# A change to a kernel

A Trainium2 kernel in raw Bass. Each change is traced through the code before it is run; then its result is given, and at the end why.

## The inputs

From the reference program:

~~~python
D_MODEL = 1024
BATCH = 1
SEQ = 1024
DEPTH = 1
D_MIX = D_MODEL
D_POOL = D_MIX // 2
POOL_WINDOWS = (2, 4, 8, 16)
N_POOL_GROUPS = len(POOL_WINDOWS)
POOL_GROUP = D_POOL // N_POOL_GROUPS
HEAD_DIM = 64
D_ATTN = D_MIX - D_POOL
N_HEADS = D_ATTN // HEAD_DIM
N_KV_HEADS = 2
GQA_GROUP = N_HEADS // N_KV_HEADS
D_KV = N_KV_HEADS * HEAD_DIM
WINDOW = 128
BLOCK = 128
IN_WIDTHS = (D_POOL, D_POOL, D_ATTN, D_KV, D_KV, D_ATTN)
D_IN = sum(IN_WIDTHS)
EPS = 1e-6
NEG_INF = -1e30
CHUNK = 64
Q_BLOCK = 128
H_FOX = 8
H_CHK = 8
W_FOX = H_FOX * HEAD_DIM
W_CHK = H_CHK * HEAD_DIM
LEFT_CHUNKS = 8
MAX_REL = 128
N_REL = 2 * MAX_REL + 1
N_BRANCH = 2
D_FF = 4 * D_MODEL
NEG = -1e30
N_IN = 3 * W_FOX + H_FOX + 3 * W_CHK + N_BRANCH * D_MODEL
SPLITS = tuple(np.cumsum([W_FOX, W_FOX, W_FOX, H_FOX, W_CHK, W_CHK, W_CHK]).tolist())
_drawn_inputs = setup_inputs
def setup_inputs(seed=0):
    out = dict(first_inputs(seed))
    for name, value in second_inputs(seed + 1).items():
        if name != "x":
            out[name + "_2"] = value
    return out
def setup_inputs(seed=0):
    import zlib
    import numpy as np
    out = dict(_drawn_inputs(seed))
    spreads = {}
    factors = {'attn_sinks': 5.432,
     'norm1_2': 8.0,
     'rel_bias_2': 3.264,
     'norm2_2': 3.597,
     'final_norm_2': 2.673}
    for name, (base, spread) in spreads.items():
        noise = np.random.default_rng([zlib.crc32(name.encode()), seed]).standard_normal(out[name].shape)
        drawn = base * np.exp(spread * noise) if base else spread * noise
        out[name] = __import__('jax').numpy.asarray(drawn.astype(out[name].dtype))
    for name, factor in factors.items():
        out[name] = (out[name] * factor).astype(out[name].dtype)
    return out
~~~

## The kernel

This version passes the check below. Parts that the changes do not touch are left out, as marked.

~~~python
from contextlib import ExitStack
import concourse.bass as bass
from concourse import mybir
F32 = mybir.dt.float32
F32R = mybir.dt.float32r
BF16 = mybir.dt.bfloat16
ALU = mybir.AluOpType
FN = mybir.ActivationFunctionType
AX = mybir.AxisListType
P = 128
S = 1024
D = 1024
# ... lines 13 to 28 left out
        self.at, self.total, self.emitting = {None: (None, 0)}, {}, False
# ... lines 30 to 44 left out
    def then_inc(self, sem, key, by=1):
        self.lane.book.note(sem, by, key)
        if self.inst is not None:
            self.inst.then_inc(sem.handle, by)
class Lane:
    def __init__(self, engine, book):
        self.engine, self.book, self.seen = engine, book, {}
    def wait_ge(self, sem, value):
        if sem is not None and self.seen.get(sem.name, 0) < value:
            self.seen[sem.name] = value
            self.engine.wait_ge(sem.handle, value)
# ... lines 56 to 61 left out
    def activation(self, o, a, fn, scale=1.0, bias=0.0, acc=None):
        if acc is None:
            return self.send(lambda e: e.activation(o, a, fn, bias=bias, scale=scale))
        return self.send(lambda e: e.activation(o, a, fn, bias=bias, scale=scale, accum_out=acc))
    def tensor_tensor(self, o, a, b, op):
        return self.send(lambda e: e.tensor_tensor(out=o, in0=a, in1=b, op=op))
# ... lines 68 to 71 left out
    def scalar_tensor_tensor(self, o, a, s, b, op0, op1):
        return self.send(lambda e: e.scalar_tensor_tensor(out=o, in0=a, scalar=s, in1=b, op0=op0, op1=op1))
# ... lines 74 to 96 left out
        self.name, self.loads, self.size, self.form, self.home, self.after = name, loads, size, form, home, after
        self.at = 0
class Ring:
    def __init__(self, units, rooms, note):
        self.units, self.next, self.note = units, 0, note
        self.free = [(r, None) for r in rooms]
        self.reached = {}
    def prepare(self, place, most=2):
# ... lines 105 to 124 left out
        self.bank, self.room, self.room_free, self.prepared, self.ended = {}, {}, {}, {}, {}
        self.sg, self.sg_free, self.sg_n = {}, {}, 0
# ... lines 127 to 130 left out
        self.n, self.step, self.i, self.keys = n, step, i, keys
# ... lines 132 to 144 left out
        self.slot = self.normed = None
        self.turned, self.applied = [], []
# ... lines 147 to 150 left out
        turn = Turn()
# ... lines 152 to 194 left out
class Memory:
# ... lines 196 to 216 left out
        self.stage = sb("stage", [P, 3, 1024], F32)
# ... lines 218 to 221 left out
        self.banks = [ctx.enter_context(nc.psum_tensor(f"b{i}", [P, 512], F32))[:] for i in range(8)]
# ... lines 223 to 228 left out
        self.p_dense, self.p_s, self.p_t, self.p_v = for_tensor
        self.a_w, self.a_ev, self.a_exp, self.a_hi = [sem(n) for n in ("a_w", "a_ev", "a_exp", "a_hi")]
        self.v_w, self.v_ev, self.v_sm, self.v_lo, self.v_o = [sem(n) for n in ("v_w", "v_ev", "v_sm", "v_lo", "v_o")]
        self.g_const, self.g_r, self.g_b = [sem(n) for n in ("g_const", "g_r", "g_b")]
# ... lines 233 to 242 left out
        self.X, self.Y = hl(self.XR), hl(self.YR)
# ... lines 244 to 250 left out
        self.rel, self.ext = YF[0:8, 12288:12545], YF[0:8, 13312:14080]
# ... lines 252 to 255 left out
        self.vT1 = WF[:, 1536:2048]
        self.sg = [WF[:, 4608 + i * 512:5120 + i * 512] for i in range(3)]
        self.pt1 = [WR[:, 2048 + i * 1024:3072 + i * 1024].rearrange("p (l c) -> p l c", l=2) for i in range(2)]
        self.e1 = [WF[:, i * 512:(i + 1) * 512] for i in range(3)]
        self.och1, self.tmp1 = WF[:, 4096:4352], WF[:, 4352:4608]
# ... lines 261 to 268 left out
        self.pt2 = [WR[:, 2816 + i * 1024:3840 + i * 1024].rearrange("p (l c) -> p l c", l=2) for i in range(4)]
        self.bias2 = [WF[:, 6912 + i * 1024:7936 + i * 1024] for i in range(2)]
        self.och2 = [WF[:, 8960 + i * 256:9216 + i * 256] for i in range(2)]
        self.tmp2, self.vT2 = WF[:, 9472:9728], WF[:, 9728:10240]
# ... lines 273 to 290 left out
        self.rooms = [self.ring_t[:, i, :] for i in range(3)]
        self.more = [YR[:, 8192 + i * 2048:10240 + i * 2048] for i in range(4)]
    def pair_rooms(self, n):
        base = (n % 2) * 8192
# ... lines 295 to 369 left out
def f32(ap):
    return ap.bitcast(F32)
# ... lines 372 to 379 left out
def half(h):
    return slice(h * 512, h * 512 + 512)
def block(t):
    return slice(t * P, t * P + P)
FIRST_STEPS, FIRST_QUOTA, SWA_QUOTA, SWA_TAIL = 10, 7, 4.5, 2
# ... lines 385 to 390 stand in the diff
def att_quota(slot):
    keys_of = band if slot.step.pair < 4 else causal
    total = 2 * sum(len(keys_of(i)) for i in range(NT))
    quanta = ATT_QUOTA if slot.step.pair < 7 else LAST_QUOTA
    return quanta * (len(slot.keys) + FIXED_KEYS) / (total + 16 * FIXED_KEYS)
def tensor_program(pe, m, at, note, units, swa, att):
    freed = [None] * 8
# ... lines 398 to 402 left out
    turn_count = [0]
# ... lines 404 to 406 left out
    place = ["in"]
    def turn_rows(stage, t, h, banks):
        for part in range(2):
# ... lines 410 to 413 left out
            pe.wait_ge(*at[freed[b]])
            for j in range(4):
                sent = pe.transpose(m.banks[b][:, block(j)], h[:, block(4 * part + j)], m.identf[:])
            sent.then_inc(m.p_t, ("turned", stage, t, part))
# ... lines 418 to 427 left out
        freed[b] = ("v", n, h)
# ... lines 429 to 432 left out
    def dense(name, acts, ready, h, banks, ks=range(KT), sub=""):
# ... lines 434 to 449 left out
        freed[b] = ("free", name + sub, h)
# ... lines 451 to 458 left out
        note.sg[name, h] = i
        note.sg_free[name, h] = note.sg_free.get(i)
        n = int(name[2])
        note.sg_free[i] = ("ogated", 8 * n + 4 * h + 3) if name[0] == "a" else ("mixed", POOL_ORDER.index(n), h)
# ... lines 463 to 470 left out
        freed[c] = ("gain0", c)
# ... lines 472 to 475 left out
    place[0] = ("first", 0)
    run(dense("k", m.X, x_ready[0], 0, (0, 1, 7)), {3: lambda: turn_rows("in", 4, m.ht[0], early),
                                                   7: lambda: turn_rows("in", 5, m.ht[1], early)})
    place[0] = ("first", 1)
    run(dense("v", m.X, x_ready[0], 0, (0, 1, 7)), {3: lambda: turn_rows("in", 6, m.ht[2], early),
                                                   7: lambda: turn_rows("in", 7, m.ht[3], early)})
    place[0] = ("first", 2)
# ... lines 483 to 489 left out
    def swa_fill():
# ... lines 491 to 494 left out
        for n in dense("ag0", m.X, x_ready[1], 1, (0, 1)):
            if n == 2:
                turn_v("s", m.vT1, 1)
            yield n
# ... lines 499 to 506 stand in the diff
        pe.wait_ge(*at["normed", stage, step.n])
        pe.wait_ge(*at[freed[b]])
        blocks = step.groups[g][0]
        for i, which in enumerate(blocks):
            sent = pe.transpose(m.banks[b][:, block(i)], e_block(step, which), m.identf[:])
        sent.then_inc(m.p_t, ("pturned", stage, step.n, g))
        note.bank["pturned", stage, step.n, g] = b
        note.room["pt", stage, step.n, g] = r
# ... lines 515 to 526 stand in the diff
            for l in range(2):
                sent = pe.matmul(m.banks[b][:, base + oc:base + oc + width], v_of(key), r[:, l, c0:c0 + width],
                                 g == 0 and i == 0 and l == 0, g == len(step.groups) - 1 and i == len(every) - 1 and l == 1)
        sent.then_inc(m.p_v, ("prod", stage, step.n, g))
        note.bank["o", stage, step.n] = b
    place[0] = ("swa", -1, 0)
# ... lines 533 to 535 left out
    out_at = [0]
    for t, turn in enumerate(swa):
        quota = SWA_TAIL if turn.slot is None else FIRST_QUOTA if t < 4 else SWA_QUOTA
        if turn.slot is not None:
# ... lines 540 to 543 left out
            pe.wait_ge(*at["free", f"q{p}", i // 4])
            b = SCORE_BANKS[s.n % 2]
            pe.wait_ge(*at[freed[b]])
# ... lines 547 to 553 left out
            freed[b] = ("top", "swa", s.n)
        place[0] = ("swa", t, 0)
        take(steps, credit, FILL[0] * quota)
        for step, g in turn.turned:
            def e_block(step, which):
                key, j = which
# ... lines 560 to 566 stand in the diff
            i, kv = step.n % 8, step.n // 16
            if i % 2 == 0:
# ... lines 569 to 575 stand in the diff
        take(steps, credit, FILL[2] * quota)
    place[0] = ("swa", len(swa), 0)
    run(steps)
    ring.reached["swa_done"] = [("normed", "swa", 31), ("prod", "swa", 31, 0), ("pturned", "swa", 31, 0), ("olow", "swa", 31)]
    def pool_mix(n):
        w = note.room["pw"][:, 0:1024].rearrange("p (l g d) -> p l g d", l=2, d=P)
        g = POOL_ORDER[n]
        for h in range(2):
# ... lines 584 to 587 left out
            pe.wait_ge(*at[freed[b]])
# ... lines 589 to 599 left out
        place[0] = ("pool", n, 2)
        run(dense(f"pg{g}", m.X, x_ready[0], 0, DENSE_BANKS), {4: lambda: pool_mix(n - 1)})
        place[0] = ("pool", n, 3)
# ... lines 603 to 646 left out
        place[0] = ("c", 0, i)
# ... lines 648 to 663 left out
        freed[b] = ("faT", h)
# ... lines 665 to 673 left out
        freed[b] = "faz"
# ... lines 675 to 684 left out
        freed[b] = "c columns"
    def turn_c():
# ... lines 687 to 689 left out
        pe.wait_ge(*at[freed[b]])
        pe.transpose(m.banks[b][0:64, 0:128], m.fw[1].rearrange("p h t -> p (h t)"), m.identf[:]).then_inc(m.p_t, "c turned")
        note.bank["c turned"] = b
        freed[b] = "c rows"
    place[0] = ("c", 1, 0)
    run(dense("v20", m.Y, h2_ready[1], 1, (0, 1)), {1: turn_fa, 4: lambda: turn_v(0, m.vT2, 0)})
    place[0] = ("c", 1, 1)
    run(dense("k20", m.Y, h2_ready[1], 1, (0, 1)), {4: lambda: turn_v(0, m.vT2, 1), 6: sum_forget})
    place[0] = ("c", 1, 2)
    run(dense("q20", m.Y, h2_ready[1], 1, (0, 1)), {2: turn_c})
    def att_fill():
        names = [f"{x}2{n}" for n in range(1, 8) for x in "kqv"] + ["gb0", "ga0", "gb1"]
        valued = None
        for name in names:
            for h in range(2):
                for step in dense(name, m.Y, h2_ready[h], h, (0, 1)):
                    if valued is not None and step == 3:
# ... lines 707 to 711 left out
    place[0] = ("att", -1, 0)
# ... lines 713 to 719 stand in the diff
            s = turn.slot
            n, j = s.step.pair, s.step.head
            quota = att_quota(s)
            q, k, _ = m.pair_rooms(n)
            for h in range(2):
                pe.wait_ge(*at["free", f"q2{n}", h])
                pe.wait_ge(*at["kdup", f"k2{n}", h])
            for x, ks in enumerate(s.parts):
                b = SCORE_BANKS[score_count[0] % 2]
                score_count[0] += 1
                pe.wait_ge(*at[freed[b]])
# ... lines 731 to 742 left out
        place[0] = ("att", t, 0)
        take(steps, credit, FILL[0] * quota)
        for step, g in turn.turned:
            def e_block(step, which):
                key, jj = which
                keys_of = band if step.pair < 4 else causal
# ... lines 749 to 772 stand in the diff
                                 ("oadd", "att", 63), ("ostored", 62), ("ostored", 63)]
    ring.prepare(("att", len(att), 1), 2)
    def gate(name):
        for h in range(2):
            group(name, m.Y, h2_ready[h], h)
# ... lines 778 to 785 left out
        place[0] = ("br", i, 2)
# ... lines 787 to 809 left out
        place[0] = ("up", 0, j, 0)
# ... lines 811 to 817 left out
        place[0] = ("up", 0, j, 1)
        run(dense(f"up0{j}", m.X, h3_ready[1], 1, (0, 1)))
    for c in range(8):
# ... lines 821 to 825 left out
        for t in range(NT):
            pair = DOWN_BANKS[t % 3]
# ... lines 828 to 849 left out
def scalar_program(act, m, at, note, units, swa, att):
    def split_high(place):
        for u in note.prepared.get(place, ()):
            room = note.room[u.name]
            hi, _ = parts_of(u, room)
            act.wait_ge(*at["staged", u.name])
            for key in note.room_free[u.name]:
                act.wait_ge(*at[key])
            act.activation(hi, staged(m, u), FN.Copy).then_inc(m.a_w, ("high", u.name))
    def turned_high(stage, t, dst, parts=(0, 1)):
        for part in parts:
            b = note.bank["turned", stage, t, part]
            view = dst[:, part * 8192:(part + 1) * 8192].rearrange("p (k l t) -> p k l t", k=4, l=2)
            act.wait_ge(*at["turned", stage, t, part])
            act.activation(view[:, :, 0, block(t)], m.banks[b].rearrange("p (k t) -> p k t", k=4), FN.Copy).then_inc(
                m.a_hi, ("ht high", stage, t, part))
    def evac_k(name, dst, h, room_free):
        b = note.bank[name, h]
        act.wait_ge(*at["dense", name, h])
        act.wait_ge(*at[room_free])
# ... lines 870 to 872 left out
        sent.then_inc(m.a_ev, ("k high", name, h))
    def evac_q(name, dst, h, room_free):
        b = note.bank[name, h]
        act.wait_ge(*at["dense", name, h])
        act.wait_ge(*at[room_free])
        for j in range(2):
# ... lines 879 to 889 stand in the diff
        act.wait_ge(*at[room_free])
        act.activation(dst[:, 4 * h:4 * h + 4, :, 0, :], m.banks[b].rearrange("p (t h c) -> p t h c", t=4, h=2),
                       FN.Copy).then_inc(m.a_hi, ("v high", n, h))
    def p_high(stage, step, g, rooms):
        b, r = note.bank["pturned", stage, step.n, g], rooms[note.room["pt", stage, step.n, g]]
        w = len(step.groups[g][0]) * P
        act.wait_ge(*at["pturned", stage, step.n, g])
        act.wait_ge(*at[note.room_free["pt", stage, step.n, g]])
        act.activation(r[:, 0, 0:w], m.banks[b][:, 0:w], FN.Copy).then_inc(m.a_hi, ("p high", stage, step.n, g))
    def square(stage, t, h, r, free):
        slot = {"in": 0, "c": 2, "f": 3}[stage]
        act.wait_ge(*at[("post", "out2", t) if stage == "f" else ("x row", stage, t)])
        act.wait_ge(*at[free])
        act.activation(h, r, FN.Square, acc=m.ssq[:, slot, t, 0:1]).then_inc(m.a_ev, ("square", stage, t))
    square("in", 0, m.ht[0], m.xt[0], None)
    for c in range(2):
        act.wait_ge(*at["gain", c])
        act.activation(m.gain0[:, half(c)], m.banks[c], FN.Copy).then_inc(m.a_ev, ("gain0", c))
# ... lines 908 to 917 left out
    split_high("v and q0 first")
    square("in", 6, m.ht[2], m.xt[6], ("turned", "in", 2, 1))
    square("in", 7, m.ht[3], m.xt[0], ("turned", "in", 3, 1))
    turned_high("in", 4, m.XR)
    turned_high("in", 5, m.XR)
    evac_k("k", m.k1, 0, None)
# ... lines 924 to 930 stand in the diff
    split_high(("first", 2))
    def swa_ended(place):
        for what in note.ended.get(place, ()):
            kind, name, h = what
            if kind == "vturned":
                v_high("s", h, m.v1, None)
# ... lines 937 to 943 stand in the diff
            elif name[0] == "u":
# ... lines 945 to 951 stand in the diff
        act.wait_ge(*at[note.sg_free[name, h]])
        act.activation(m.sg[i], m.banks[note.bank[name, h]], FN.Tanh, scale=0.5).then_inc(m.a_ev, ("tanh", name, h))
    def evac_u(n, g, h):
        act.wait_ge(*at["dense", f"u{g}", h])
        act.wait_ge(*at["top", "swa", 15 if n == 0 else 31])
        act.wait_ge(*at["pool mean", n - 2] if n > 1 else (None, 0))
# ... lines 958 to 963 stand in the diff
            n = P * len(s.keys)
            stats = m.st[:, s.n % 4, :, :]
            act.wait_ge(*at["shift", "swa", s.n])
            for j in range(2):
                e = m.e1[s.n % 3][:, j * 256:j * 256 + n]
# ... lines 969 to 983 stand in the diff
                b = note.bank["o", "swa", step.n]
# ... lines 985 to 987 left out
                act.wait_ge(*at["oadd", "swa", step.n - 2] if step.n > 1 else (None, 0))
# ... lines 989 to 998 stand in the diff
        act.wait_ge(*at["mix", n - 1, 1] if n else (None, 0))
        act.activation(m.pooled[:, 0, :], m.SS[(g + 1) % 2], FN.Copy).then_inc(m.a_hi, ("pooled high", n))
    def mixed_high(n, h):
        act.wait_ge(*at["mixed", n, h])
        act.activation(m.Y[POOL_SLOT[n]][:, 0, half(h)], m.ptmp[h], FN.Copy).then_inc(m.a_hi, ("mhigh", n, h))
    split_high(("pool", 0, 0))
# ... lines 1005 to 1020 left out
    def post_y(t):
# ... lines 1022 to 1024 left out
        if t > 3:
            act.wait_ge(*at["turned", "c", t - 4, 1])
# ... lines 1027 to 1077 left out
    act.activation(az, az, FN.Exp, scale=-1.0).then_inc(m.a_ev, "fz exp")
# ... lines 1079 to 1085 left out
    act.activation(az.rearrange("p h t -> p (h t)"), m.banks[note.bank["forget summed"]][:, 0:64], FN.Copy,
                   scale=-1.0).then_inc(m.a_ev, "c columns")
    evac_k("k20", k2, 1, wo_done)
    split_high(("c", 1, 1))
    act.wait_ge(*at["c turned"])
    act.activation(m.crows, m.banks[note.bank["c turned"]][0:64, 0:128], FN.Copy).then_inc(m.a_ev, "c rows")
    evac_q("q20", q2, 1, wo_done)
    split_high(("c", 1, 2))
    def att_ended(place):
        for what in note.ended.get(place, ()):
            kind, name, h = what
            if kind == "vturned":
                v_high(name, h, m.pair_rooms(name)[2], ("prod", "att", 8 * name - 9, last_group(0)) if name > 1 else wo_done)
            elif name[0] == "g":
                evac_th(name, h)
            else:
                n = int(name[2])
                q, k, v = m.pair_rooms(n)
                scored = ("score", "att", 16 * n - 17, 0) if n > 1 else wo_done
                if name[0] == "k":
                    evac_k(name, k, h, scored)
                elif name[0] == "q":
# ... lines 1108 to 1114 stand in the diff
        act.wait_ge(*at["dense", name, h])
# ... lines 1116 to 1124 left out
        act.activation(dst[:, half(h)], m.banks[note.bank[name, h]], FN.Tanh, scale=0.5).then_inc(
            m.a_ev, ("free", name, h))
    act.wait_ge(*at["turned", "c", 7, 1])
    act.wait_ge(*at["c stored"])
# ... lines 1129 to 1134 stand in the diff
            stats = m.st[:, s.n % 4, :, :]
# ... lines 1136 to 1159 stand in the diff
    def br_gate(name):
# ... lines 1161 to 1264 left out
    step = s.step
# ... lines 1266 to 1268 left out
def vector_program(dve, m, at, note, units, swa, att):
# ... lines 1270 to 1284 left out
    def mean_square(stage, slot, t, parts=1):
# ... lines 1286 to 1299 left out
    def q_low(name, dst, h, room_free):
# ... lines 1301 to 1303 left out
        for j in range(2):
            rows, other = slice(64 * j, 64 * j + 64), slice(64 - 64 * j, 128 - 64 * j)
# ... lines 1306 to 1315 left out
    def p_low(stage, step, g, rooms):
        b, r = note.bank["pturned", stage, step.n, g], rooms[note.room["pt", stage, step.n, g]]
        w = len(step.groups[g][0]) * P
        dve.wait_ge(*at["p high", stage, step.n, g])
        dve.wait_ge(*at[note.room_free["pt", stage, step.n, g]])
        dve.tensor_tensor(r[:, 1, 0:w], m.banks[b][:, 0:w], f32(r[:, 0, 0:w]), ALU.subtract).then_inc(
            m.v_lo, ("plow", stage, step.n, g))
# ... lines 1323 to 1330 left out
        for i, (c0, c1) in enumerate(halves):
# ... lines 1332 to 1368 left out
    dve.tensor_scalar(m.nsink, m.sink, -1.0, ALU.mult).then_inc(m.v_ev, "nsink")
    dve.reciprocal(m.rcount, m.ramp).then_inc(m.v_ev, "rcount")
    dve.tensor_scalar(m.pscale, m.pscale, 0.5, ALU.mult).then_inc(m.v_ev, "pscale")
    def swa_ended(t, xs):
        for x in xs:
            for kind, name, h in note.ended.get(("swa", t, x), ()):
                if kind == "vturned":
                    v_low("s", h, m.v1, None)
                elif name == "k":
                    k_low("k", m.k1, h, None)
                elif name[0] == "q":
                    p = int(name[1])
# ... lines 1381 to 1386 stand in the diff
        nj = 2 if stage == "swa" else 1
        dve.wait_ge(*at["exp", stage, s.n])
        if stage == "swa":
            dve.tensor_tensor(stats[:, 0:2, 7], stats[:, 0:2, 3], stats[:, 0:2, 6], ALU.add).then_inc(
                m.v_sm, ("with sink", s.n))
# ... lines 1392 to 1400 stand in the diff
            stats = m.st[:, s.n % 4, :, :]
# ... lines 1402 to 1410 left out
            h2 = slice(2 * (s.n // 8), 2 * (s.n // 8) + 2)
            dve.wait_ge(*at["top", "swa", s.n])
            dve.wait_ge(*at["nsink"])
            dve.scalar_tensor_tensor(stats[:, 0:2, 2], stats[:, 0:2, 0], -1.0, m.nsink[:, h2], ALU.mult, ALU.min).then_inc(
                m.v_sm, ("shift", "swa", s.n))
# ... lines 1416 to 1429 stand in the diff
            for j in range(2):
# ... lines 1431 to 1441 stand in the diff
        dve.wait_ge(*at["free", f"u{g}", 1])
# ... lines 1443 to 1453 left out
        dve.scalar_tensor_tensor(o, cur, 1.0 / w, u, ALU.mult, ALU.subtract).then_inc(m.v_ev, ("pool full", n))
        dve.wait_ge(*at["pool full", n])
        dve.wait_ge(*at["rcount"])
        dve.tensor_tensor(o[:, 0:w], cur[:, 0:w], m.rcount[:, 0:w], ALU.mult).then_inc(m.v_ev, ("pool start", n))
        dve.wait_ge(*at["pool start", n])
        dve.tensor_tensor(o[:, 0:w], o[:, 0:w], u[:, 0:w], ALU.subtract).then_inc(m.v_ev, ("pool mean", n))
    def pooled_low(n):
        g = POOL_ORDER[n]
        dve.wait_ge(*at["pooled high", n])
        dve.tensor_tensor(m.pooled[:, 1, :], m.SS[(g + 1) % 2], f32(m.pooled[:, 0, :]), ALU.subtract).then_inc(
            m.v_lo, ("pooled", n))
    def mixed(n, h):
        g = POOL_ORDER[n]
        dve.wait_ge(*at["mix", n, h])
        dve.wait_ge(*at["free", f"pg{g}", h])
# ... lines 1469 to 1578 left out
    dve.tensor_tensor(d, d, ln, ALU.add).then_inc(m.v_ev, "fz log1p")
    dve.wait_ge(*at["fz log1p"])
    dve.scalar_tensor_tensor(lf, z, 0.0, d, ALU.min, ALU.subtract).then_inc(m.v_ev, "log f")
    dve.memset(ps[:, :, 0:1], 0.0).then_inc(m.v_ev, ("forget so far", 0))
    for i in range(1, NT):
        dve.wait_ge(*at["forget so far", i - 1])
        dve.tensor_tensor(ps[:, :, i:i + 1], ps[:, :, i - 1:i], lf[:, :, i - 1:i], ALU.add).then_inc(
# ... lines 1586 to 1593 left out
    def att_ended(t, xs):
        for x in xs:
            for kind, name, h in note.ended.get(("att", t, x), ()):
                if kind == "vturned":
                    v_low(name, h, m.pair_rooms(name)[2], ("prod", "att", 8 * name - 9, last_group(0)) if name > 1 else wo_done)
                elif name[0] in "kq":
                    n = int(name[2])
                    q, k, _ = m.pair_rooms(n)
                    scored = ("score", "att", 16 * n - 17, 0) if n > 1 else wo_done
                    if name[0] == "k":
# ... lines 1604 to 1617 stand in the diff
            hc = 2 * step.pair + step.head
# ... lines 1619 to 1621 left out
            if step.before is not None:
                dve.wait_ge(*at["pturned", "att", step.before.n, len(step.before.groups) - 1])
            for x, ks in enumerate(s.parts):
                w, off = len(ks) * P, (ks[0] - s.keys[0]) * P
                b0 = (ks[0] - s.i + 4) * P if step.pair < 4 else ks[0] * P
# ... lines 1627 to 1629 left out
            dve.wait_ge(*at["top", "att", s.n, len(s.parts) - 1])
            if len(s.parts) == 1:
                dve.tensor_scalar(stats[:, 0, 2:3], stats[:, 0, 0:1], -1.0, ALU.mult).then_inc(m.v_sm, ("shift", "att", s.n))
            else:
# ... lines 1634 to 1648 stand in the diff
    def br_gate():
# ... lines 1650 to 1654 left out
    def br_branch(i):
        rooms = m.work1 if i == 1 else m.work
        for which in (1, 0):
            for h in range(2):
# ... lines 1659 to 1663 left out
                dve.wait_ge(*at["free", f"g{'ab'[which]}{i}", h])
                dve.scalar_tensor_tensor(r, r, 1.0, m.banks[note.bank[name, h]], ALU.add, ALU.mult).then_inc(
                    m.v_ev, ("free", name, h))
                if which == 0:
                    dve.wait_ge(*at["free", name, h])
                    dve.wait_ge(*at["prod", "att", 63, last_group(0)])
                    dve.tensor_tensor(m.merged[i][:, half(h)], rooms[0][:, half(h)], rooms[1][:, half(h)], ALU.add).then_inc(
# ... lines 1671 to 1751 left out
    def row_out(t, parts):
# ... lines 1753 to 1755 left out
        for x in range(parts):
            cs = slice(x * 1024 // parts, (x + 1) * 1024 // parts)
            dve.scalar_tensor_tensor(r[:, cs], r[:, cs], m.ssq[:, 4, t, 3:4], m.g2[:, cs], ALU.mult, ALU.mult).then_inc(
# ... lines 1759 to 1765 left out
    for c in range(8):
# ... lines 1767 to 1769 left out
        for t in range(NT):
            final = c == 7 and t == NT - 1
            for x, b in enumerate(note.bank["down", c, t]):
                dve.wait_ge(*at["down", c, t, x if final else 1])
                dve.tensor_tensor(m.x2[t][:, half(x)], m.x2[t][:, half(x)], m.banks[b], ALU.add).then_inc(
                    m.v_ev, ("x2", c, t, x))
            if c == 7:
                mean_square("end", 4, t, 2 if final else 1)
# ... lines 1778 to 1784 stand in the diff
    dve.wait_ge(*at["ohalf", "swa", n])
# ... lines 1786 to 1806 stand in the diff
        s = m.ssq[:, slot, t, :]
# ... lines 1808 to 1810 left out
    def k_dup(name, dst, h):
        for j in range(2):
            rows, other = slice(64 * j, 64 * j + 64), slice(64 - 64 * j, 128 - 64 * j)
            pool.wait_ge(*(at["k low", name, h, 0] if j == 0 else at["free", name, h]))
            pool.dma_start(dst[other, j, :, half(h)], dst[rows, j, :, half(h)]).then_inc(
                m.d_k[h], ("kdup", name, h) if j else ("kdup first", name, h), 16)
    pool.memset(m.identf[:], 0.0).then_inc(m.g_const, "c0")
# ... lines 1818 to 1835 left out
    for u in note.prepared["k first"]:
        hi, lo = parts_of(u, note.room[u.name])
        pool.wait_ge(*at["high", u.name])
        pool.tensor_tensor(lo[:, 0:512], staged(m, u)[:, 0:512], f32(hi[:, 0:512]), ALU.subtract).then_inc(m.g_b, "k half")
        pool.tensor_tensor(lo[:, 512:1024], staged(m, u)[:, 512:1024], f32(hi[:, 512:1024]), ALU.subtract).then_inc(
# ... lines 1841 to 1845 left out
    for h in range(8):
        pool.tensor_scalar(m.swb[:, h, :], m.dist, -(2.0 ** -(h + 1)), ALU.mult).then_inc(
            m.g_const, "swa bias" if h == 7 else ("swa bias", h))
    pool.wait_ge(*at["turned", "in", 7, 1])
    pool.dma_start(m.rel, m.rel_bias_2[0]).then_inc(m.d_ext, "rel", 16)
    pool.wait_ge(*at["rel"])
    pool.tensor_copy(m.ext[:, 0:511], m.rel[:, 256:257].to_broadcast([8, 511])).then_inc(m.g_b, "ext far")
    pool.tensor_copy(m.ext[:, 511:767], m.back).then_inc(m.g_b, "ext near")
    pool.memset(m.ext[:, 767:768], 0.0).then_inc(m.g_b, "ext")
    pool.wait_ge(*at["ext"])
    pool.dma_start(m.ext_d, m.ext).then_inc(m.d_ext, "ext saved", 16)
    pool.wait_ge(*at["ext saved"])
# ... lines 1858 to 1868 stand in the diff
        rstd("y", 1, t)
        rstd("c", 2, t)
    def bias_mask(hc):
        r = m.bias2[hc % 2]
        pool.wait_ge(*at["band loaded", hc])
        pool.memset(r[0:64, 576:640], NEG).then_inc(m.g_b, ("bias first", hc))
        pool.memset(r[64:128, 0:64], NEG).then_inc(m.g_b, ("bias", hc))
# ... lines 1876 to 1880 left out
    for t in range(-1, len(att) + 1):
# ... lines 1882 to 1885 left out
        slot = att[t].slot if 0 <= t < len(att) else None
        if slot is not None and slot.n % 8 == 7 and slot.n // 8 + 2 < 8:
            bias_mask(slot.n // 8 + 2)
    for stage, slot in (("f", 3), ("end", 4)):
        for t in range(NT):
            rstd(stage, slot, t)
def sync_program(sp, m, at, note, units, swa, att):
# ... lines 1893 to 1901 left out
        for c0, c1, form, src in u.loads:
# ... lines 1903 to 1911 left out
        for place in places:
# ... lines 1913 to 1990 left out
    def o_store(step):
        own = slice(64 * step.head, 64 * step.head + 64)
# ... lines 1993 to 1997 left out
    for t, turn in enumerate(att):
        for step, g in (att[t - 1].applied if t > 0 else ()):
# ... lines 2000 to 2045 left out
    at = Book()
    units, swa, att = m.units(), turns_of(swa_slots()), turns_of(att_slots())
    at.begin(False)
    note = Note()
# ... lines 2050 to 2052 left out
    note = Note()
# ... lines 2054 to 2091 left out
~~~

## The check

Each version is built for the chip and then run in the instruction-level simulator with its race detector on. The run must end, and the outputs must be finite and agree with the reference within bounds. A version can fail by a data race, a semaphore race, a deadlock, NaN or inf, wrong values, a read of memory that it has not written, or a refusal by the build. The simulator fills memory that was never written with NaN and refuses most reads of bytes that still belong to an earlier tile.

## Change 1, to the kernel above

~~~diff
--- before.py
+++ after.py
@@ -385,6 +385,7 @@
 LEAD, ATT_QUOTA, LAST_QUOTA, ATT_TAIL, FIXED_KEYS = 6, 48, 37, 3, 2
 DENSE_BANKS = (0, 1, 2, 3, 4, 7)
 TURN_BANKS, SCORE_BANKS, OUT_BANKS = (5, 6), (2, 3), (4, 7)
+ATT_TURN_BANKS, ATT_OUT_BANK = (5, 6, 7), 4
 LAST_TURN_BANKS = (5, 6, 4, 7)
 NATURAL_BANKS = ((0, 1), (2, 3), (4, 7))
 DOWN_BANKS = ((2, 3), (4, 7), (5, 6))
@@ -499,8 +500,8 @@
         for name in ("q1", "ag1", "q2", "ag2", "q3", "ag3", "u3", "pg3"):
             for h in range(2):
                 yield from dense(name, m.X, x_ready[h], h, (0, 1))
-    def turn_weights(stage, step, g, e_block, rooms):
-        b = TURN_BANKS[turn_count[0] % 2]
+    def turn_weights(stage, step, g, e_block, rooms, banks):
+        b = banks[turn_count[0] % len(banks)]
         turn_count[0] += 1
         r = room_count[0] % len(rooms)
         room_count[0] += 1
@@ -515,12 +516,12 @@
         note.room_free["pt", stage, step.n, g] = note.room.get(("pt", stage, r))
         note.room["pt", stage, r] = ("prod", stage, step.n, g)
         freed[b] = ("plow", stage, step.n, g)
-    def products(stage, step, g, v_of, v_keys, rooms, base, b):
+    def products(stage, step, g, v_of, v_keys, rooms, base, b, room_free):
         pe.wait_ge(*at["plow", stage, step.n, g])
         if g == 0:
             for key in v_keys:
                 pe.wait_ge(*at[key])
-            pe.wait_ge(*at[freed[b]])
+            pe.wait_ge(*at[room_free])
         r = rooms[note.room["pt", stage, step.n, g]]
         every = step.groups[g][1]
         for i, (key, c0, width, oc) in enumerate(every):
@@ -560,7 +561,7 @@
                 i = step.n % 8
                 at_ = j * 256 + (key - max(0, i - 1)) * P
                 return m.e1[step.n % 3][:, at_:at_ + P]
-            turn_weights("swa", step, g, e_block, m.pt1)
+            turn_weights("swa", step, g, e_block, m.pt1, TURN_BANKS)
         place[0] = ("swa", t, 1)
         take(steps, credit, FILL[1] * quota)
         for step, g in turn.applied:
@@ -569,7 +570,7 @@
                 out_at[0] += 1
             b = OUT_BANKS[out_at[0] % 2]
             products("swa", step, g, lambda key: m.v1[:, key, kv, :, :].rearrange("p l c -> p (l c)"),
-                     [("v", "s", h) for h in range(i // 4 + 1)], m.pt1, (i % 2) * 256, b)
+                     [("v", "s", h) for h in range(i // 4 + 1)], m.pt1, (i % 2) * 256, b, freed[b])
             if i % 2:
                 freed[b] = ("oadd", "swa", step.n)
         place[0] = ("swa", t, 2)
@@ -713,7 +714,6 @@
     steps = att_fill()
     credit = [0.0]
     take(steps, credit, LEAD)
-    out_at = [0]
     for t, turn in enumerate(att):
         quota = ATT_TAIL
         if turn.slot is not None:
@@ -749,24 +749,22 @@
                 first = keys_of(2 * step.a)
                 c = first.index(key) if jj == 0 else len(first) + keys_of(2 * step.a + 1).index(key)
                 return m.E2[0 if step.a >= 2 else 1][:, block(c)]
-            turn_weights("att", step, g, e_block, m.pt2)
+            turn_weights("att", step, g, e_block, m.pt2, ATT_TURN_BANKS)
         place[0] = ("att", t, 1)
         take(steps, credit, FILL[1] * quota)
         for step, g in turn.applied:
-            if g == 0:
-                out_at[0] += 1
-            b = OUT_BANKS[out_at[0] % 2]
             v, j = m.pair_rooms(step.pair)[2], step.head
             products("att", step, g, lambda key: v[:, key, j, :, :].rearrange("p l c -> p (l c)"),
-                     [("v", step.pair, h) for h in range(2)], m.pt2, 0, b)
+                     [("v", step.pair, h) for h in range(2)], m.pt2, 0, ATT_OUT_BANK,
+                     ("oadd", "att", step.n - 1) if step.n else freed[ATT_OUT_BANK])
             if g == len(step.groups) - 1:
-                freed[b] = ("oadd", "att", step.n)
                 if step.n == 55:
                     ring.reached["v6_done"] = [("prod", "att", 55, g)]
         place[0] = ("att", t, 2)
         take(steps, credit, FILL[2] * quota)
         if turn.slot is None or turn.slot.step.pair == 7:
             ring.prepare(place[0], 1)
+    freed[ATT_OUT_BANK] = ("oadd", "att", 63)
     place[0] = ("att", len(att), 0)
     run(steps)
     ring.reached["att7_done"] = [("score", "att", 127, 0), ("prod", "att", 63, last_group(0)), ("normed", "att", 63),
@@ -879,11 +877,11 @@
             rows = slice(64 * j, 64 * j + 64)
             sent = act.activation(dst[rows, j, half(h)], m.banks[b][rows, :], FN.Copy, scale=0.125)
         sent.then_inc(m.a_ev, ("q high", name, h))
-    def evac_v(name, vT, h, room_free):
+    def evac_v(name, vT, h, room_free, scale=1.0):
         b = note.bank[name, h]
         act.wait_ge(*at["dense", name, h])
         act.wait_ge(*at[room_free])
-        act.activation(vT, m.banks[b], FN.Copy).then_inc(m.a_ev, ("free", name, h))
+        act.activation(vT, m.banks[b], FN.Copy, scale=scale).then_inc(m.a_ev, ("free", name, h))
     def v_high(n, h, dst, room_free):
         b = note.bank["vturned", n, h]
         act.wait_ge(*at["vturned", n, h])
@@ -924,7 +922,7 @@
     split_high(("first", 0))
     turned_high("in", 6, m.XR)
     turned_high("in", 7, m.XR)
-    evac_v("v", m.vT1, 0, None)
+    evac_v("v", m.vT1, 0, None, 0.5)
     split_high(("first", 1))
     v_high("s", 0, m.v1, None)
     evac_q("q0", m.q1[0], 0, ("h", "in", 6))
@@ -937,7 +935,7 @@
             elif name == "k":
                 evac_k("k", m.k1, h, None)
             elif name == "v":
-                evac_v("v", m.vT1, h, ("vturned", "s", 0))
+                evac_v("v", m.vT1, h, ("vturned", "s", 0), 0.5)
             elif name[0] == "q":
                 p = int(name[1])
                 evac_q(name, m.q1[p % 2], h, ("score", "swa", 8 * p - 9) if p > 1 else ("h", "in", 6))
@@ -945,7 +943,14 @@
                 evac_u(0, 3, h)
             else:
                 evac_gate(name, h)
-        split_high(place)
+    def swa_split(t):
+        for x in range(3):
+            split_high(("swa", t, x))
+    def out_high(n):
+        c = slice((n % 8 - 1) * P, (n % 8 + 1) * P)
+        act.wait_ge(*at["ogated", n])
+        act.wait_ge(*at["ext saved"])
+        act.activation(m.Y[4 + n // 8][:, 0, c], m.och1, FN.Copy).then_inc(m.a_hi, ("ohigh", n))
     def evac_gate(name, h):
         i = note.sg[name, h]
         act.wait_ge(*at["dense", name, h])
@@ -958,6 +963,7 @@
         act.activation(m.U[n % 2][:, half(h)], m.banks[note.bank[f"u{g}", h]], FN.Copy).then_inc(
             m.a_ev, ("free", f"u{g}", h))
     swa_ended(("swa", -1, 0))
+    swa_split(-1)
     for t, turn in enumerate(swa):
         if turn.slot is not None:
             s = turn.slot
@@ -969,15 +975,12 @@
                 act.activation(e, e, FN.Exp, bias=stats[:, j, 2:3], acc=stats[:, j, 3:4])
             act.wait_ge(*at["sink shift", s.n])
             act.activation(stats[:, 0:2, 6], stats[:, 0:2, 5], FN.Exp).then_inc(m.a_exp, ("exp", "swa", s.n))
+        for step, g in turn.turned:
+            p_high("swa", step, g, m.pt1)
+        swa_ended(("swa", t, 0))
         for step, g in (swa[t - 2].applied if t > 1 else ()):
             if step.n % 2:
-                c = slice((step.n % 8 - 1) * P, (step.n % 8 + 1) * P)
-                act.wait_ge(*at["ogated", step.n])
-                act.wait_ge(*at["ext saved"])
-                act.activation(m.Y[4 + step.n // 8][:, 0, c], m.och1, FN.Copy).then_inc(m.a_hi, ("ohigh", step.n))
-        swa_ended(("swa", t, 0))
-        for step, g in turn.turned:
-            p_high("swa", step, g, m.pt1)
+                out_high(step.n)
         swa_ended(("swa", t, 1))
         for step, g in turn.applied:
             if step.n % 2:
@@ -989,10 +992,10 @@
                 act.activation(tm[0:64], o4[64:128, :, 0, :], FN.Copy)
                 act.activation(tm[64:128], o4[0:64, :, 1, :], FN.Copy).then_inc(m.a_ev, ("ohalf", "swa", step.n))
         swa_ended(("swa", t, 2))
-    n = 31
-    act.wait_ge(*at["ogated", n])
-    act.activation(m.Y[7][:, 0, 6 * P:8 * P], m.och1, FN.Copy).then_inc(m.a_hi, ("ohigh", n))
+        swa_split(t)
+    out_high(31)
     swa_ended(("swa", len(swa), 0))
+    swa_split(len(swa))
     def pooled_high(n):
         g = POOL_ORDER[n]
         act.wait_ge(*at["pool mean", n])
@@ -1108,7 +1111,9 @@
                     evac_q(name, q, h, scored)
                 else:
                     evac_v(name, m.vT2, h, ("vturned", n - 1, 1) if h == 0 else ("vturned", n, 0))
-        split_high(place)
+    def att_split(t):
+        for x in range(3):
+            split_high(("att", t, x))
     def evac_th(name, h):
         which, i = (0 if name[1] == "a" else 1), int(name[2])
         dst = m.work1[which] if i == 1 else m.work[which]
@@ -1129,6 +1134,7 @@
     for t in (5, 6, 7):
         act.wait_ge(*at["x1 stored", t])
     att_ended(("att", -1, 0))
+    att_split(-1)
     for t, turn in enumerate(att):
         if turn.slot is not None:
             s = turn.slot
@@ -1136,24 +1142,25 @@
             e = score_room(m, s)
             act.wait_ge(*at["shift", "att", s.n])
             act.activation(e, e, FN.Exp, bias=stats[:, 0, 2:3], acc=stats[:, 0, 3:4]).then_inc(m.a_exp, ("exp", "att", s.n))
-        att_ended(("att", t, 0))
         for step, g in turn.turned:
             p_high("att", step, g, m.pt2)
         if turn.slot is not None:
             act.wait_ge(*at["one over", "att", s.n])
             act.activation(e, e, FN.Copy, scale=stats[:, 0, 4:5]).then_inc(
                 m.a_exp, ("normed", "att", s.step.n) if s.i % 2 else ("normed first", s.step.n))
+        att_ended(("att", t, 0))
         att_ended(("att", t, 1))
         for step, g in turn.applied:
             if g == len(step.groups) - 1:
                 own, other = slice(64 * step.head, 64 * step.head + 64), slice(64 - 64 * step.head, 128 - 64 * step.head)
                 act.wait_ge(*at["prod", "att", step.n, g])
                 act.wait_ge(*at["oadd", "att", step.n - 1] if step.n else (None, 0))
-                act.activation(m.tmp2[own, :], m.banks[note.bank["o", "att", step.n]][other, 0:256], FN.Copy).then_inc(
+                act.activation(m.tmp2[own, :], m.banks[ATT_OUT_BANK][other, 0:256], FN.Copy).then_inc(
                     m.a_ev, ("ohalf", "att", step.n))
         att_ended(("att", t, 2))
+        att_split(t)
     att_ended(("att", len(att), 0))
-    split_high(("att", len(att), 1))
+    att_split(len(att))
     count = [0]
     def br_prep(i, x):
         split_high(("br", i, x))
@@ -1381,6 +1388,8 @@
                     q_low(name, m.q1[p % 2], h, ("score", "swa", 8 * p - 9) if p > 1 else ("h", "in", 6))
                 elif name[0] in "ap":
                     gate_of(name, h)
+    def swa_split(t):
+        for x in range(3):
             split_low(("swa", t, x))
     def one_over(stage, s, total):
         stats = m.st[:, s.n % 4, :, :]
@@ -1392,9 +1401,8 @@
             dve.wait_ge(*at["with sink", s.n])
         dve.reciprocal(stats[:, 0:nj, 4], stats[:, 0:nj, total]).then_inc(m.v_sm, ("one over", stage, s.n))
     swa_ended(-1, (0, 1, 2))
+    swa_split(-1)
     for t, turn in enumerate(swa):
-        for step, g in turn.applied:
-            p_low("swa", step, g, m.pt1)
         if turn.slot is not None:
             s = turn.slot
             n = P * len(s.keys)
@@ -1416,14 +1424,8 @@
             dve.wait_ge(*at["shift", "swa", s.n])
             dve.tensor_tensor(stats[:, 0:2, 5], stats[:, 0:2, 2], m.sink[:, h2], ALU.add).then_inc(
                 m.v_sm, ("sink shift", s.n))
-        for step, g in (swa[t - 3].applied if t > 2 else ()):
-            if step.n % 2:
-                swa_out_low(dve, m, at, step.n)
-        for step, g in (swa[t - 1].applied if t > 0 else ()):
-            if step.n % 2:
-                swa_out(dve, m, at, note, step.n)
-        if t:
-            swa_ended(t - 1, (0,))
+        for step, g in turn.applied:
+            p_low("swa", step, g, m.pt1)
         if turn.slot is not None:
             one_over("swa", s, 7)
             dve.wait_ge(*at["one over", "swa", s.n])
@@ -1431,11 +1433,17 @@
                 e = m.e1[s.n % 3][:, j * 256:j * 256 + n]
                 sent = dve.tensor_scalar(e, e, stats[:, j, 4:5], ALU.mult)
             sent.then_inc(m.v_sm, ("normed", "swa", s.n))
+        for step, g in (swa[t - 1].applied if t > 0 else ()):
+            if step.n % 2:
+                swa_out(dve, m, at, note, step.n)
         if t:
-            swa_ended(t - 1, (1, 2))
-    swa_out_low(dve, m, at, 31)
+            swa_ended(t - 1, (0, 1, 2))
+        if t > 1:
+            swa_split(t - 2)
     swa_ended(len(swa) - 1, (0, 1, 2))
     swa_ended(len(swa), (0, 1, 2))
+    for t in (len(swa) - 2, len(swa) - 1, len(swa)):
+        swa_split(t)
     def pool_mean(n):
         g = POOL_ORDER[n]
         u, w = m.U[n % 2], 2 << g
@@ -1604,14 +1612,15 @@
                         k_low(name, k, h, scored)
                     else:
                         q_low(name, q, h, scored)
+    def att_split(t):
+        for x in range(3):
             split_low(("att", t, x))
     dve.wait_ge(*at["turned", "c", 7, 1])
     for t in (5, 6, 7):
         dve.wait_ge(*at["x1 stored", t])
     att_ended(-1, (0, 1, 2))
+    att_split(-1)
     for t, turn in enumerate(att):
-        for step, g in turn.applied:
-            p_low("att", step, g, m.pt2)
         if turn.slot is not None:
             s = turn.slot
             step = s.step
@@ -1634,15 +1643,20 @@
                 dve.negative_max(stats[:, 0, 2:3], stats[:, 0, 0:2]).then_inc(m.v_sm, ("shift", "att", s.n))
         for step, g in (att[t - 1].applied if t > 0 else ()):
             if g == len(step.groups) - 1:
-                att_out(dve, m, at, note, step)
-        if t:
-            att_ended(t - 1, (0,))
+                att_out(dve, m, at, step)
+        for step, g in turn.applied:
+            p_low("att", step, g, m.pt2)
         if turn.slot is not None:
             one_over("att", s, 3)
         if t:
-            att_ended(t - 1, (1, 2))
+            att_ended(t - 1, (0, 1, 2))
+        if t > 1:
+            att_split(t - 2)
     att_ended(len(att) - 1, (0, 1, 2))
+    att_split(len(att) - 2)
+    att_split(len(att) - 1)
     att_ended(len(att), (0, 1, 2))
+    att_split(len(att))
     count = [0]
     def br_prep(x):
         split_low(("br", count[0], x))
@@ -1778,7 +1792,6 @@
                 row_out(t, 2 if final else 1)
             split_low(("down", c, t))
 def swa_out(dve, m, at, note, n):
-    p, i = n // 8, n % 8
     o4 = m.banks[note.bank["o", "swa", n]].rearrange("p (s h t) -> p s h t", s=2, h=2)
     oc = m.och1.rearrange("p (s t) -> p s t", s=2)
     tm = m.tmp1.rearrange("p (s t) -> p s t", s=2)
@@ -1786,21 +1799,12 @@
     dve.wait_ge(*at["olow", "swa", n - 2] if n > 1 else (None, 0))
     dve.tensor_tensor(oc[0:64], o4[0:64, :, 0, :], tm[0:64], ALU.add)
     dve.tensor_tensor(oc[64:128], o4[64:128, :, 1, :], tm[64:128], ALU.add).then_inc(m.v_o, ("oadd", "swa", n))
-    c0 = (i % 4 - 1) * P
-    dve.wait_ge(*at["oadd", "swa", n])
-    dve.wait_ge(*at["free", f"ag{p}", i // 4])
-    dve.scalar_tensor_tensor(m.och1, m.och1, 0.5, m.sg[note.sg[f"ag{p}", i // 4]][:, c0:c0 + 256], ALU.mult,
-                             ALU.mult).then_inc(m.v_o, ("ogated", n))
-def swa_out_low(dve, m, at, n):
-    y, c = m.Y[4 + n // 8], slice((n % 8 - 1) * P, (n % 8 + 1) * P)
-    dve.wait_ge(*at["ohigh", n])
-    dve.tensor_tensor(y[:, 1, c], m.och1, f32(y[:, 0, c]), ALU.subtract).then_inc(m.v_o, ("olow", "swa", n))
-def att_out(dve, m, at, note, step):
+def att_out(dve, m, at, step):
     own = slice(64 * step.head, 64 * step.head + 64)
     r = m.och2[step.n % 2]
     dve.wait_ge(*at["ohalf", "att", step.n])
     dve.wait_ge(*at["ostored", step.n - 2] if step.n > 1 else (None, 0))
-    dve.tensor_tensor(r[own, :], m.banks[note.bank["o", "att", step.n]][own, 0:256], m.tmp2[own, :], ALU.add).then_inc(
+    dve.tensor_tensor(r[own, :], m.banks[ATT_OUT_BANK][own, 0:256], m.tmp2[own, :], ALU.add).then_inc(
         m.v_o, ("oadd", "att", step.n))
 def gpsimd_program(pool, m, at, note, units, swa, att):
     def rstd(stage, slot, t):
@@ -1858,11 +1862,24 @@
     for h in range(8):
         pool.dma_start(m.band_d[h, :, 0:768], m.ext_d[h:h + 1, :].partition_broadcast(P)).then_inc(
             m.d_ext, "band" if h == 7 else ("band", h), 16)
+    def swa_gate(n):
+        p, i = n // 8, n % 8
+        c0 = (i % 4 - 1) * P
+        pool.wait_ge(*at["oadd", "swa", n])
+        pool.wait_ge(*at["free", f"ag{p}", i // 4])
+        pool.tensor_tensor(m.och1, m.och1, m.sg[note.sg[f"ag{p}", i // 4]][:, c0:c0 + 256], ALU.mult).then_inc(
+            m.g_b, ("ogated", n))
+        y, c = m.Y[4 + p], slice((i - 1) * P, (i + 1) * P)
+        pool.wait_ge(*at["ohigh", n])
+        pool.tensor_tensor(y[:, 1, c], m.och1, f32(y[:, 0, c]), ALU.subtract).then_inc(m.g_b, ("olow", "swa", n))
     for t in range(-1, len(swa) + 1):
         for x in range(3):
             for kind, name, h in note.ended.get(("swa", t, x), ()):
                 if (kind, name) == ("dense", "k"):
                     k_dup("k", m.k1, h)
+        for step, g in (swa[t - 1].applied if 0 < t <= len(swa) else ()):
+            if step.n % 2:
+                swa_gate(step.n)
     for stage, slot, t in (("y", 1, 0), ("y", 1, 1), ("c", 2, 0), ("y", 1, 2), ("c", 2, 1), ("c", 2, 2)):
         rstd(stage, slot, t)
     for t in range(3, NT):
~~~

### Trace

1. Hunks in order.
 - `ATT_TURN_BANKS` is (5, 6, 7) and `ATT_OUT_BANK` is 4.
 - `turn_weights` takes `banks`; `products` takes `room_free`. SWA passes its old values.
 - Attention products all use bank 4, waiting on `("oadd","att",n-1)`. After the loop `freed[4]` is oadd 63.
 - `evac_v` gains `scale`, 0.5 for both halves of `vT1`.
 - ACT: `p_high` (and `normed` in attention) moves ahead of `*_ended(t,0)`, `out_high` after it, and splits go to the end of the turn.
 - DVE: `p_low` moves behind `shift`, `swa_out` behind `normed`, ended work is merged, and low splits run two turns late.
 - Gating and the low part of och1 move from DVE to GpSimd, on `g_b` instead of `v_o`.

2. Values. Before, the gate was `och1*0.5*sg`; now it is `och1*sg` with v halved. Half 0 goes through `evac_v("v", m.vT1, 0, None, 0.5)`, and half 1 through the `name == "v"` branch, also 0.5. Attention calls `evac_v(name, m.vT2, ...)` with default 1.0. Halving is a power of two, so the high/low split keeps its precision. The values agree.

3. och1 ownership, n=1, then 3, then 31. DVE writes both halves and increments `oadd 1`. GpSimd waits `oadd 1` and `free ag0 h0`, multiplies in place and increments `ogated 1`. ACT waits that, writes `Y[4][:,0,0:256]` and increments `ohigh 1`. GpSimd waits it, writes the low part and increments `olow 1`. DVE at n=3 waits `olow 1` before overwriting och1. For n=31 the slice is 768:1024 of Y[7], and `ring.reached["swa_done"]` names `olow 31`. GpSimd's second read of och1 follows its own write through `ogated` → ACT → `ohigh`, so the lack of a barrier between Q7 cores, stated in the Trainium skill on GPSIMD, is covered.

4. Operands on GpSimd: och1, sg and Y are all SBUF, with no PSUM. The f32r low output has the form of the existing `"k first"` subtraction. Could the low write touch `ext` before it is saved? ACT waits `ext saved` before `ohigh`, and GpSimd waits `ohigh`. Legal and ordered.

5. sg reuse. `note.sg_free` names `("ogated", 8n+4h+3)`, now incremented by the engine that reads sg, so the overwrite is guarded. A cycle is possible: if ACT in turn t waited on an ogated whose step was applied in turn t, DVE would need `exp(t+1)` before its moved `swa_out`. Counting fill, 10 steps (`FIRST_STEPS`) come before turn 0 and 28 from turns 0–3, then 4.5 a turn. ag1 h1, the fourth gate, comes after roughly 70 steps, near turn 11, and needs ogated 3, several turns old. ag2 h1 lands near turn 18 and needs 11; ag3 h1 near 25 needs 19. Each has a margin of several turns.

6. Moved `p_low`. PE turn t issues scores, then `turn_weights`, whose bank may need plow of groups turned at t-1. DVE turn t first needs `top` of slot t, which needs the scores issued before, `pturned` of an earlier step and the bias. `p high` of those groups was issued by ACT in turn t-1. `att_out` before it needs `ohalf` from ACT turn t-1. No cycle.

7. Single output bank. For n=0 the wait is `freed[4]`; for n=1 it is oadd 0; for n=63 it is oadd 62. If step n-1 finishes in turn t and step n starts in t+1, DVE turn t+1 does `att_out(n-1)` and then the p_low that PE needs anyway. If both fell in one turn, oadd n-1 would sit behind `top` of t+1 and PE would stop. `turns_of` is left out. A step spans two slots, and the largest has 15 key blocks, about four groups, or two a turn, which fits separate turns. The printed lines show no overlap.

8. Accumulation in bank 4: `g == 0 and i == 0 and l == 0` starts each step after oadd n-1. Both its readers are then done, since oadd follows `ohalf`. ACT reads `m.banks[ATT_OUT_BANK]` after `prod n`, and DVE reads after `ohalf`. No bank collision. Groups of a step accumulate without another writer.

9. Bank 7 as a turn bank: its first use waits `freed[7]` from the earlier dense work, and later uses wait plow. `p_high` and `p_low` look up `note.bank["pturned",...]`. Dense fill in attention is on (0, 1) and scores on (2, 3). The bank of `turn_v` is left out; its `freed[b] = ("v", n, h)` keeps data order whatever it is.

10. ACT order. `p_high` now waits `pturned` before evacuating groups ended at (t,0). Could PE's fill 0 need such an evacuation? Reusing bank 0 or 1 needs a whole eight-step group in between. The attention quota is at most 48·10/104 = 4.6 steps for the whole turn. `turn_v` at step 3 of the next group needs five steps in one fill, more than that quota. FIRST_QUOTA is 7 for the turn, and fill 0 is a share of it; FILL is left out. `normed` needs DVE's `one over`, which needs exp of this turn, already issued.

11. Splits. DVE does low(t-2) in turn t, low(-1) before the loop, and the last two and `len` after it: every index once. ACT covers -1, 0..len-1 and len. Weights ready two turns late would stop PE only with a short lead. A unit carries 16 steps, 3.5 turns at 4.5, and three rooms put two other units ahead of a newly prepared one. For staging, three slots: the unit three before must have its low part done before ACT gets past this split. At one prepare a turn, low(t-3) would come in DVE turn t-1. Prepares clustered four in two turns would be a cycle; the printed rate does not suggest that.

12. `swa_gate` behind `k_dup` on GpSimd: k_dup at turn t waits on k low in DVE turn t+1. That needs exp(t+1), issued by ACT before `out_high`, and `olow n-2`, gated earlier. It drains.

13. Weighing: data orders and arithmetic close. The remaining risk is a deadlock from the single output bank or the delayed splits, resting on unseen scheduling lists. The riskiest new access is the overwrite of bank 4, closed by `("oadd", "att", step.n - 1)`. The forecast is a pass, with a hang as the alternative.

Verdict before the run: it passes the check (chance of passing: 80 in 100).

### Result

The version passed the check. It also gave the right result on a Trainium2 chip.

## Why change 1 passed

A near version failed with a data race:

~~~text
PsumBankConflict: PSUM bank conflict (core 0): PE WRITE(b4) and the earlier Activation READ(b4) both use PSUM bank 4, partitions 64-95, and nothing orders them: the earlier instruction is Activation instruction #375 and engine PE is only synchronized with Activation instructions through #373.
Prior Instruction I-11203 : ACT Activation wait:S[p_v]>=35 out=[dt.float32@Wf_set+9472:[[10240, 64], [1, 256]]] in=[dt.float32@b4_set+32768:[[512, 64], [1, 256]], 0, 1, 0] func=ActivationFunctionType.Copy  update:S[a_ev]++1
[cut]
~~~

From that version to this one (the hunks that bear on the fault; one other is left out):

~~~diff
--- before.py
+++ after.py
@@ -756,6 +756,6 @@
             v, j = m.pair_rooms(step.pair)[2], step.head
             products("att", step, g, lambda key: v[:, key, j, :, :].rearrange("p l c -> p (l c)"),
-                     [("v", step.pair, h) for h in range(2)], m.pt2, (step.n % 2) * 256, ATT_OUT_BANK,
-                     ("oadd", "att", step.n - 2) if step.n > 1 else freed[ATT_OUT_BANK])
+                     [("v", step.pair, h) for h in range(2)], m.pt2, 0, ATT_OUT_BANK,
+                     ("oadd", "att", step.n - 1) if step.n else freed[ATT_OUT_BANK])
             if g == len(step.groups) - 1:
                 if step.n == 55:
@@ -1156,6 +1156,5 @@
                 act.wait_ge(*at["prod", "att", step.n, g])
                 act.wait_ge(*at["oadd", "att", step.n - 1] if step.n else (None, 0))
-                c0 = (step.n % 2) * 256
-                act.activation(m.tmp2[own, :], m.banks[ATT_OUT_BANK][other, c0:c0 + 256], FN.Copy).then_inc(
+                act.activation(m.tmp2[own, :], m.banks[ATT_OUT_BANK][other, 0:256], FN.Copy).then_inc(
                     m.a_ev, ("ohalf", "att", step.n))
         att_ended(("att", t, 2))
@@ -1803,8 +1802,8 @@
 def att_out(dve, m, at, step):
     own = slice(64 * step.head, 64 * step.head + 64)
-    r, c0 = m.och2[step.n % 2], (step.n % 2) * 256
+    r = m.och2[step.n % 2]
     dve.wait_ge(*at["ohalf", "att", step.n])
     dve.wait_ge(*at["ostored", step.n - 2] if step.n > 1 else (None, 0))
-    dve.tensor_tensor(r[own, :], m.banks[ATT_OUT_BANK][own, c0:c0 + 256], m.tmp2[own, :], ALU.add).then_inc(
+    dve.tensor_tensor(r[own, :], m.banks[ATT_OUT_BANK][own, 0:256], m.tmp2[own, :], ALU.add).then_inc(
         m.v_o, ("oadd", "att", step.n))
 def gpsimd_program(pool, m, at, note, units, swa, att):
~~~

The place most easily broken is bank 4, which every attention step now writes. Before step n's first product, `products` waits `room_free`, here `("oadd", "att", step.n - 1) if step.n else freed[ATT_OUT_BANK]`. `att_out` waits `ohalf` of its step and increments `oadd` on its own read of the bank. So `oadd` n-1 proves that ACT's copy and DVE's add are both finished before PE writes again.

The near version put odd and even steps in the two 256-column halves and waited only `("oadd", "att", step.n - 2)`. The halves share no bytes, but they share the bank. The message reports a PE write to b4 and an earlier ACT read of b4, `[[512, 64], [1, 256]]`. That read starts at partition 64 and goes into the `tmp2` region, so it is the `ohalf` copy. PE was synchronized with ACT through #373 and the read is #375. The pair is likely step n's product against step n-1's copy; the step numbers are not printed.

The deciding rule is in the Trainium skill on PSUM: two engines on one bank and quadrant collide even at disjoint columns. The message applies the same rule. The other new paths also close: v is scaled by 0.5 in both halves, and och1 passes through `oadd`, `ogated`, `ohigh` and `olow` in turn.

The trace in hindsight. Step 8 decided it, with the wait named in step 7: `oadd` n-1 follows `ohalf` n-1, so both readers are done. Recounted: the largest quota is 48·10/104 = 4.6, the gates that step 5 names (ag1 h1, ag2 h1 and ag3 h1) need ogated 3, 11 and 19 if the three sg rooms are taken in turn, and the n=31 slice is 768:1024. Step 7 rests on the left-out `turns_of`, step 9 on the left-out bank of `turn_v`, step 10 on `FILL`, and steps 5 and 11 on estimated turn counts and unseen prepare places. The pass settles the hang doubts for this schedule: no two steps share a turn in a way that stops PE, and the delayed splits do not close a cycle. The chip gave the right result too.

To carry over. When successive results move into one PSUM bank, check that the next TensorE write waits for every other engine's read of that bank in the quadrants it writes, including reads at other columns, since disjoint column halves do not separate them.
